# A change to a kernel

A Trainium2 kernel in raw Bass. Each change is traced through the code before it is run; then its result is given, and at the end why.

## The inputs

From the reference program:

~~~python
D_MODEL = 1024
BATCH = 1
SEQ = 512
DEPTH = 2
N_MEM = 256
HEAD_DIM = 64
N_MEM_HEADS = 4
MEM_WIDTH = N_MEM_HEADS * HEAD_DIM
CONV_WIDTH = D_MODEL - MEM_WIDTH
CONV_K = 3
N_Q_HEADS = CONV_WIDTH // HEAD_DIM
N_KV_HEADS = 4
GROUP = N_Q_HEADS // N_KV_HEADS
Q_WIDTH = N_Q_HEADS * HEAD_DIM
KV_WIDTH = N_KV_HEADS * HEAD_DIM
A_PROJ = 3 * CONV_WIDTH + MEM_WIDTH
B_PROJ = Q_WIDTH + MEM_WIDTH
WINDOW = 128
BLOCK = 128
REL_BUCKETS = 32
REL_MAX_DIST = 128
D_FF = ((8 * D_MODEL + 3 * 256 - 1) // (3 * 256)) * 256
N_A = DEPTH // 2
N_B = DEPTH - N_A
EPS = 1e-5
DEPTH_2 = 1
NSA_HEADS = 8
NSA_KV_GROUPS = 2
NSA_HEAD_DIM = 64
NSA_WIDTH = NSA_HEADS * NSA_HEAD_DIM
NSA_KV_WIDTH = NSA_KV_GROUPS * NSA_HEAD_DIM
CMP_LEN = 32
CMP_STRIDE = 16
CMP_HIDDEN = 256
SEL_BLOCK = 64
SEL_TOPN = 16
WINDOW_2 = 512
Q_BLOCK = 128
ROPE_THETA = 500000.0
ROPE_DIM = NSA_HEAD_DIM // 4
RET_HEADS = 4
RET_QK_DIM = 128
RET_V_DIM = 256
RET_QK_WIDTH = RET_HEADS * RET_QK_DIM
RET_CHUNK = 128
def setup_inputs(seed=0):
    out = dict(first_inputs(seed))
    for name, value in second_inputs(seed + 1).items():
        if name != "x":
            out[name + "_2"] = value
    return out
def setup_inputs(seed=0):
    import zlib
    import numpy as np
    out = dict(_drawn_inputs(seed))
    spreads = {}
    factors = {'kv_norm': 4.045,
     'b_sinks': 6.336,
     'mem_norm': 7.334,
     'b_nsa_gate_2': 8.0,
     'cmp_pe_k_2': 64.0,
     'cmp_pe_v_2': 8.0}
    for name, (base, spread) in spreads.items():
        noise = np.random.default_rng([zlib.crc32(name.encode()), seed]).standard_normal(out[name].shape)
        drawn = base * np.exp(spread * noise) if base else spread * noise
        out[name] = __import__('jax').numpy.asarray(drawn.astype(out[name].dtype))
    for name, factor in factors.items():
        out[name] = (out[name] * factor).astype(out[name].dtype)
    return out
~~~

## The kernel

This version passes the check below. Parts that the changes do not touch are left out, as marked.

~~~python
import math
import concourse.bass as bass
import numpy as np
from concourse import mybir
F32 = mybir.dt.float32
R32 = mybir.dt.float32r
BF16 = mybir.dt.bfloat16
ACT = mybir.ActivationFunctionType
ALU = mybir.AluOpType
AX = mybir.AxisListType
P = 128
S = 512
D = 1024
KT = D // P
NMEM = 256
HD = 64
# ... lines 17 to 20 left out
CT = 6
RAW = 4
SLOT = HALF * P
# ... lines 24 to 42 left out
N_Q0 = 100
N_KV1 = 103
# ... lines 45 to 47 left out
N_FFN1 = 124
N_DOWN1 = 168
N_SECOND = 184
N_GATE = 194
N_RET = 195
N_ZN = 211
# ... lines 54 to 56 left out
N_FIN = 255
# ... lines 58 to 61 left out
FIRST_TILES = [6, 7, 0, 1, 2]
LATE_TILES = [3, 4, 5]
NCMP = 31
CLEN = 32
CSTRIDE = 16
GH = 4
# ... lines 68 to 72 left out
def out_index(n):
    return n if n <= N_DOWN0 else n - 8 if n <= N_DOWN1 else n - 16
def build(nc, a, out):
    K1 = 1024
    ROW = 2 * K1
# ... lines 78 to 80 left out
    main = [(base + ROW - 1) // ROW * ROW]
    first_row = main[0]
    g0 = (limit - 2 * FT * ROW) // ROW * ROW
    rest = [g0 + 2 * FT * ROW]
    def at(name, shape, dtype, offset):
        return nc.alloc_sbuf_tensor_at(name, shape, dtype, offset=offset)
    def sb(region, name, shape, dtype=F32):
        size = int(np.prod(shape[1:])) * (2 if dtype == BF16 else 4)
        t = at(name, shape, dtype, region[0])
        region[0] += (size + 31) // 32 * 32
        return t
# ... lines 92 to 94 left out
    raw = sb(main, "raw", [P, RAW, SLOT])
    w_hi = sb(main, "w_hi", [P, 2, SLOT], R32)
    w_lo = sb(main, "w_lo", [P, 2, SLOT], R32)
    tmp_at = main[0]
    tmp = sb(main, "tmp", [P, 4, S])
    rstd = sb(main, "rstd", [P, S])
    diag_at = main[0]
    diag_hi = sb(main, "diag_hi", [P, TB, P], R32)
    acc_at = main[0]
    acc = sb(main, "acc", [P, S])
    mk1_at = main[0]
    mk1 = sb(main, "mk1", [P, 2, NMEM])
    mv1 = sb(main, "mv1", [P, 2, NMEM])
    acc2 = sb(main, "acc2", [P, S])
    ahead = sb(main, "ahead", [P, S], BF16)
    ones_r = sb(main, "ones_r", [P, P], R32)
# ... lines 111 to 117 stand in the diff
    gains = sb(rest, "gains", [P, 8, KT])
    conv_w = sb(rest, "conv_w", [P, CT, 3])
# ... lines 120 to 122 left out
    kc = sb(rest, "kc", [P, 2 * NCMP])
# ... lines 124 to 178 left out
    qn = at("qn", [P, GH, S], F32, g0)
    ks = at("ks", [P, S], F32, g0 + 8 * K1)
    kw = at("kw", [P, S], F32, g0 + 10 * K1)
    windows = [at(f"windows{i}", [P, CLEN // 2, 2 * NCMP], F32, g0 + (12 + 8 * i) * K1) for i in range(2)]
    p_n = at("p_n", [P, 2, GH, S], F32, g0 + 12 * K1)
# ... lines 184 to 190 left out
    oa = at("oa", [P, GH, S], F32, g0 + 40 * K1)
    gate_rows = at("gate_rows", [2 * GW, 24], F32, g0 + 46 * K1)
# ... lines 193 to 199 stand in the diff
    vr = at("vr", [P, TB, RH * RDV], F32, g0 + 72 * K1)
    ya_hi = at("ya_hi", [P, GH, S], R32, g0)
    ya_lo = at("ya_lo", [P, GH, S], R32, g0 + 8 * K1)
# ... lines 203 to 217 left out
    ps = nc.alloc_psum_tensor("ps", [P, 8, S], F32)
    def sem(name):
        return nc.alloc_semaphore(name)
    raw_in = [sem(f"raw_in{i}") for i in range(RAW)]
    x_in = [sem(f"x_in{i}") for i in range(KT)]
    mem_in = sem("mem_in")
# ... lines 224 to 229 stand in the diff
    w_hi_ready = sem("w_hi_ready")
    w_lo_ready = sem("w_lo_ready")
    blk_done = sem("blk_done")
    lin_read = sem("lin_read")
# ... lines 234 to 246 left out
    a_lo_ready = sem("a_lo_ready")
    mem_hi_ready = sem("mem_hi_ready")
    mem_lo_ready = sem("mem_lo_ready")
    conv_step = sem("conv_step")
# ... lines 251 to 264 left out
    ym_lo_ready = sem("ym_lo_ready")
# ... lines 266 to 316 left out
    cmp_gelu = sem("cmp_gelu")
    cmp_turned = sem("cmp_turned")
# ... lines 319 to 324 stand in the diff
    gate_mm = sem("gate_mm")
    gate_ready = sem("gate_ready")
# ... lines 327 to 331 left out
    cm_pT = sem("cm_pT")
# ... lines 333 to 369 left out
        bank, at = SW_PLACE[s][g]
# ... lines 371 to 375 left out
    def late_width(n):
        return len(FIRST_TILES) * P if N_OUT1 <= n < N_OUT2 else len(LATE_TILES) * P if N_OUT2 <= n < N_FFN1 else KT * P
    NS = 16
    NS_FIRST, RT_FIRST = N_RET, N_ZN + 1
# ... lines 380 to 386 left out
    ROPE = {N_SECOND: (0, kcr[:]), **{N_SECOND + 4 + t: (0, qn[:, t, :]) for t in range(GH)},
# ... lines 388 to 394 left out
    ROPES, TURNS = sorted(ROPE), sorted(TURN)
# ... lines 396 to 424 left out
    def bank_of(n):
# ... lines 426 to 431 left out
        if n < N_QM1:
# ... lines 433 to 439 stand in the diff
            def load(n, slot, src, w):
                sp.wait_ge(w_lo_ready, n - (RAW - 1))
                sp.dma_start(raw[:, slot, 0:w], src).then_inc(raw_in[slot], 16)
            mid = KT * P // 2
            sp.dma_start(gains[:], a["gains"]).then_inc(gains_in, 16)
            for n in range(2):
                sp.dma_start(raw[:, n, 0:mid], a["w8"][n][:, 0:mid]).then_inc(first_in[n], 16)
            for k in range(1, KT):
                sp.dma_start(x[:, k, :], a["xT"][:, k, :]).then_inc(x_in[k], 16)
                if k == 3:
                    for n in range(2):
                        sp.dma_start(raw[:, n, mid:KT * P], a["w8"][n][:, mid:KT * P]).then_inc(raw_in[n], 16)
            for n in range(2, RAW):
                sp.dma_start(raw[:, n, 0:KT * P], a["w8"][n]).then_inc(raw_in[n], 16)
# ... lines 454 to 460 left out
            for dst, src in ((w2, "cmp_w2"), (masks, "masks")):
                sp.dma_start(dst[:], a[src]).then_inc(small2_in, 16)
# ... lines 463 to 470 left out
            for n in range(N_QM1, N_OUT1):
                load(n, n % RAW, a["w8"][n - N_QM1 + N_DOWN0], KT * P)
                if n == N_QM1 + 3:
                    sp.wait_ge(lin_read, out_index(N_QM1))
# ... lines 475 to 489 left out
            for n in range(N_SECOND, N_GATE):
                if n == N_SECOND + RAW:
                    sp.wait_ge(lin_read, out_index(N_SECOND))
# ... lines 493 to 503 left out
            with sp.Fori(0, (N_ZR - N_MA) // RAW, 1) as i:
                for j in (0, 2):
                    load(i * RAW + (N_MA + j), (N_MA + j) % RAW, a["w8b"][i * 2 + (B_MA + j // 2)], KT * P)
                    load(i * RAW + (N_MA + j + 1), (N_MA + j + 1) % RAW, a["w_nsa_o"][i * 2 + j // 2], GH * P)
# ... lines 508 to 510 left out
            sp.wait_ge(zl_ready, GH + KT)
# ... lines 512 to 517 left out
            sp.wait_ge(out_done, 16 * 2 * TB)
        @block.gpsimd
# ... lines 520 to 525 stand in the diff
                pool.memset(acc[:], 0.0).then_inc(acc_ready, 1)
                pool.wait_ge(acc_ready, SQUARES * v + 1)
# ... lines 528 to 534 left out
            def power(v, tiles=TB):
                pool.wait_ge(norm_var, v + 1)
                pool.wait_ge(half_ready, 1)
                pool.tensor_tensor(rs[:, 0:tiles], var[:, 0:tiles], half[:, 0:tiles], ALU.pow)\
# ... lines 539 to 570 left out
                pool.wait_ge(acc2_ready, k + 1)
                pool.tensor_tensor(acc2[:], acc2[:], sq2[:, k % 2, :], ALU.add).then_inc(acc2_ready, 1)
# ... lines 573 to 578 stand in the diff
                pool.wait_ge(lin_read, out_index(n) + 1)
                pool.tensor_tensor(dst, strip_of(n), (rope_n, rope_r)[kind][:, 0, :], ALU.mult)\
# ... lines 581 to 595 left out
        def _(act):
            act.dma_start(x[:, 0, :], a["xT"][:, 0, :]).then_inc(x_in[0], 16)
            def split(n, w, slot=None, raw_slot=None, count=None):
                slot = n % 2 if slot is None else slot
                raw_slot = n % RAW if raw_slot is None else raw_slot
                act.wait_ge(raw_in[raw_slot], 16 * (n // RAW + 1) if count is None else count)
                if not isinstance(n, int) or n >= 2:
                    act.wait_ge(blk_done, n - 1)
                act.activation(w_hi[:, slot, 0:w], raw[:, raw_slot, 0:w], ACT.Copy)\
                    .then_inc(w_hi_ready, 1)
            def square(v, k, slot, src, cols=S, first=False):
# ... lines 607 to 611 left out
                act.activation(sq[:, slot, 0:cols], src, ACT.Square).then_inc(sq_ready, 1)
# ... lines 613 to 615 left out
            def spread(v, dst, cols=S):
                act.wait_ge(norm_spread, v + 1)
                act.activation(dst, ps[:, stat_bank, 0:cols], ACT.Copy).then_inc(rstd_ready, 1)
# ... lines 619 to 641 left out
            def mem_evac(layer, t, r):
# ... lines 643 to 646 left out
                act.activation(pT[:, r, 1, :], ps[:, 7, :], ACT.Copy).then_inc(mem_pT1, 1)
            def mem_out(layer, t):
                act.wait_ge(mem_pv, 2 * layer + t + 1)
                dst = ym_hi[:, t, :] if layer else y_hi[:, CT + t, :]
                act.activation(dst, ps[:, mem_out_bank[layer], :], ACT.Copy).then_inc(ym_hi_ready, 1)
            act.wait_ge(ones_ready, 1)
            act.activation(half[:], ones[:, 0:TB], ACT.Copy, scale=-0.5).then_inc(half_ready, 1)
            mid = KT * P // 2
            def first_half(n):
                act.wait_ge(first_in[n], 16)
                act.activation(w_hi[:, n, 0:mid], raw[:, n, 0:mid], ACT.Copy).then_inc(first_hi, 1)
            def second_half(n):
                act.wait_ge(raw_in[n], 16)
                act.activation(w_hi[:, n, mid:KT * P], raw[:, n, mid:KT * P], ACT.Copy).then_inc(w_hi_ready, 1)
# ... lines 661 to 670 left out
            act.wait_ge(raw_in[2], 16)
            act.activation(third_hi[:], raw[:, 2, 0:KT * P], ACT.Copy).then_inc(w_hi_ready, 1)
# ... lines 673 to 682 left out
            def conv_out(i):
                act.wait_ge(conv_step, 5 * i + 5)
                act.activation(y_hi[:, i, :], y_s[:], ACT.Copy).then_inc(yc_hi_ready, 1)
            for n in range(N_QM0, N_OUT0 + 1):
# ... lines 687 to 702 left out
                if n == 4:
                    act.wait_ge(table_mm, 1)
                    act.activation(table[:], ps[0:12, 6, 0:NREL], ACT.Copy, scale=-1.0).then_inc(table_ready, 1)
                    act.wait_ge(small_in, 16 * 4)
                    act.activation(sinks[:], sinks[:], ACT.Copy, scale=-1.0).then_inc(sinks_ready, 1)
                if n == 3:
                    spread(V_MIX0, rstd[:])
                if n in (3, 4, 5):
                    for k in ((0, 1, 2, 3), (4, 5), (6, 7))[n - 3]:
                        square(V_MEM, k, k % 2, memx[:, k, :], NMEM, first=k < 2)
# ... lines 713 to 717 left out
                    mem_out(0, MEM_AT[0][n - MEM_LAG[0]])
            act.wait_ge(table_ready, 1)
# ... lines 720 to 726 stand in the diff
                    for j in range(2):
                        n = i * 4 + (n0 + 2 * j)
# ... lines 729 to 731 left out
                        count = (i + (r0 + 1 + j)) * 16
                        m = i * 2 + j
                        if first and j == 0:
                            split(n + 2, w, 0, 2, count)
                            spread(v, rstd[:])
                            split(n + 3, w, 1, 3, count)
# ... lines 738 to 742 left out
                        act.activation(g_hi[:, m, :], tmp[:, 2 * j + 1, :], ACT.Copy).then_inc(g_hi_ready, 1)
# ... lines 744 to 749 left out
            def down(n0, q0, v, g, r0):
                def body(i, first=False, last=False):
                    for j in range(2):
                        n = i * 4 + (n0 + 2 * j)
                        w = KT * P if last and j else SLOT
                        count = (i + (r0 + 1 + (1 if j else 0))) * 16
# ... lines 756 to 765 left out
            act.wait_ge(lin_read, out_index(N_QM1))
# ... lines 767 to 777 left out
            def sw_evac(u, s):
# ... lines 779 to 781 left out
                tiles = sw_unit(u)[2] // P
                act.activation(pT_sw[s][:, 0:tiles, :], ps[:, 6:6 + tiles, 0:GROUP * P], ACT.Copy)\
                    .then_inc(sw_pT, 1)
            def sw_out(u):
                hp, b, _, _ = sw_unit(u)
                act.wait_ge(sw_pv, u + 1)
                act.activation(y_hi[:, GROUP * hp:GROUP * hp + GROUP, b * P:(b + 1) * P],
                               ps[:, 1, 0:GROUP * P].rearrange("p (g t) -> p g t", g=GROUP),
                               ACT.Copy).then_inc(ys_hi_ready, 1)
# ... lines 791 to 816 left out
            act.wait_ge(lin_read, out_index(N_SECOND))
            act.dma_start(rope_n[:], a["rope"][0]).then_inc(rope_in, 16)
            act.dma_start(rope_r[:], a["rope"][1]).then_inc(rope_in, 16)
            def ns_exps(u):
                keys = ns_unit(u)[3]
                for j in range(GH):
                    act.wait_ge(ns_max, GH * u + j + 1)
# ... lines 824 to 826 left out
            def ns_normalise(u):
                keys = ns_unit(u)[3]
                act.wait_ge(ns_den, 2 * u + 2)
                act.wait_ge(ns_exp, GH * u + GH)
# ... lines 831 to 833 left out
            def ns_evac(u, js):
                b, jp, br, keys = ns_unit(u)
                if u:
                    act.wait_ge(ns_pv, u)
                for j in js:
                    act.wait_ge(ns_turned, GH * u + j + 1)
                    act.activation(pT_n[:, 0:b + 1, j * P:(j + 1) * P],
                                   ps[:, 6 + j % 2, 0:keys].rearrange("p (c t) -> p c t", t=P), ACT.Copy)\
                        .then_inc(ns_pTa, 1)
# ... lines 843 to 849 left out
            def ret_evac(h):
                act.wait_ge(rt_turned, 2 * h + 2)
                act.activation(ob[h // 2][:, h % 2 * 2 + 1, :], ps[:, 7, :], ACT.Copy).then_inc(rt_ob1, 1)
            def gate_split():
                by_tile = w_hi[:, N_GATE % 2, 0:2 * GW * KT].rearrange("p (k h c) -> p k h c", k=KT, h=2)
                act.wait_ge(raw_in[N_GATE % RAW], 16 * (N_GATE // RAW + 1))
                act.wait_ge(blk_done, N_GATE - 1)
                act.activation(by_tile[:, :, 0, :],
                               raw[:, N_GATE % RAW, 0:GW * KT].rearrange("p (k c) -> p k c", k=KT), ACT.Copy)\
                    .then_inc(w_hi_ready, 1)
            def last_split(n):
                act.wait_ge(raw_in[n % RAW], 16 * (n // RAW + 1))
                act.wait_ge(blk_done, N_FIN)
                act.activation(last_hi[:, n % 2], raw[:, n % RAW, 0:KT * P], ACT.Copy).then_inc(w_hi_ready, 1)
            def gate_strip(n, func):
                e = gated_index(n)
                act.wait_ge(lin_read, out_index(n) + 1)
                act.activation(tmp[:, e % 4, :], tmp[:, e % 4, :], func).then_inc(gated, 1)
            def rounded(i, src, dst):
                act.wait_ge(prod_ready, i + 1)
                act.activation(dst, src, ACT.Copy).then_inc(zh_ready, 1)
# ... lines 871 to 889 left out
            for n in range(N_SECOND, N_END):
# ... lines 891 to 911 left out
                if n in (N_SECOND + 4, N_SECOND + 5):
                    for m in on_tensor(n):
                        act.wait_ge(turn_mm, turned_before(m)[1] + 1)
                        act.activation(TURN[m], ps[:, turn_bank(m), :].rearrange("p (b f) -> p b f", b=TB),
                                       ACT.Copy).then_inc(turn_ready, 1)
# ... lines 917 to 934 left out
                if n == RT_FIRST - 1:
                    act.wait_ge(ns_turned, GH * NS)
# ... lines 937 to 939 left out
            act.wait_ge(zl_ready, GH + 2 * KT)
# ... lines 941 to 946 left out
        def _(dve):
            def split(n, w, slot=None, raw_slot=None):
                slot = n % 2 if slot is None else slot
                raw_slot = n % RAW if raw_slot is None else raw_slot
                dve.wait_ge(w_hi_ready, n + 1)
                dve.tensor_tensor(w_lo[:, slot, 0:w], raw[:, raw_slot, 0:w],
                                  w_hi[:, slot, 0:w].bitcast(F32), ALU.subtract).then_inc(w_lo_ready, 1)
            def operand(k, g, count):
                dve.wait_ge(a_hi_ready, count)
                dve.scalar_tensor_tensor(a_lo[:, k, :], x[:, k, :], gains[:, g, bass.ds(k, 1)],
                                         a_hi[:, k, :].bitcast(F32), ALU.mult, ALU.subtract)\
                    .then_inc(a_lo_ready, 1)
# ... lines 959 to 962 left out
            def diagonal(v, tiles=TB, rs=rs):
# ... lines 964 to 966 left out
                dve.tensor_copy(rs_hi[:, 0:tiles], rs[:, 0:tiles]).then_inc(norm_part, 1)
# ... lines 968 to 976 left out
            def scaled(n, bank, dst, factor=None):
                dve.wait_ge(blk_done, n + 1)
# ... lines 979 to 983 left out
            def memory_scaled(n, bank, dst):
                dve.wait_ge(blk_done, n + 1)
                dve.tensor_tensor(dst, ps[:, bank, 0:NMEM], rmem[:], ALU.mult).then_inc(lin_read, 1)
            def residual(k, n, bank):
                dve.wait_ge(blk_done, n + 1)
# ... lines 989 to 1008 left out
            def mem_out(layer, t):
                dve.wait_ge(ym_hi_ready, 2 * layer + t + 1)
                hi, lo = (ym_hi[:, t, :], ym_lo[:, t, :]) if layer else (y_hi[:, CT + t, :], y_lo[:, CT + t, :])
                dve.tensor_tensor(lo, ps[:, mem_out_bank[layer], :], hi.bitcast(F32), ALU.subtract)\
                    .then_inc(ym_lo_ready, 1)
            mid = KT * P // 2
            def first_half(n):
                dve.wait_ge(first_hi, n + 1)
                dve.tensor_tensor(w_lo[:, n, 0:mid], raw[:, n, 0:mid], w_hi[:, n, 0:mid].bitcast(F32),
                                  ALU.subtract).then_inc(first_lo, 1)
            def second_half(n):
                dve.wait_ge(w_hi_ready, n + 1)
                dve.tensor_tensor(w_lo[:, n, mid:KT * P], raw[:, n, mid:KT * P],
                                  w_hi[:, n, mid:KT * P].bitcast(F32), ALU.subtract).then_inc(w_lo_ready, 1)
            def first_square(k):
                dve.wait_ge(sq_ready, k + 1)
                dve.wait_ge(acc_ready, 1 + k)
                dve.tensor_tensor(acc[:], acc[:], sq[:, k % 2, :], ALU.add).then_inc(acc_ready, 1)
            def mem_low(k):
                dve.wait_ge(mem_hi_ready, k + 1)
                dve.scalar_tensor_tensor(mem_lo[:, k, :], memx[:, k, :], gains[:, G_MEM, k:k + 1],
                                         mem_hi[:, k, :].bitcast(F32), ALU.mult, ALU.subtract)\
                    .then_inc(mem_lo_ready, 1)
            for k in range(KT):
# ... lines 1033 to 1036 left out
                if k == 3:
                    second_half(0)
# ... lines 1039 to 1047 stand in the diff
                    .then_inc(yc_lo_ready, 1)
            def convolve_now(n, i):
                dve.wait_ge(lin_read, n + 1)
# ... lines 1051 to 1058 stand in the diff
                                             ALU.mult, ALU.add).then_inc(conv_step, 1)
            def convolve_gate(n, i):
                dve.wait_ge(lin_read, n + 1)
                dve.tensor_tensor(y_s[:], y_s[:], u_s[:], ALU.mult).then_inc(conv_step, 1)
            def l0_epilogue(n):
                bank = bank_of(n)
                if n < N_CONV0:
                    scaled(n, bank, qm0[:, n, :], SCALE)
# ... lines 1067 to 1081 left out
                elif what == 1:
                    scaled(n, bank, v_s[:])
                    convolve_now(n, i)
                    if i:
                        convolve_back(i)
# ... lines 1087 to 1095 left out
                    .then_inc(mv_ready, 1)
            for n in range(N_QM0, N_OUT0 + 1):
# ... lines 1098 to 1104 stand in the diff
                        l0_epilogue(m)
                if n == 9:
# ... lines 1107 to 1112 left out
                if N_CONV < n < N_OUT0:
                    split(n + 1, KT * P)
                if n - MEM_LAG[0] in MEM_AT[0]:
                    mem_evac(0, MEM_AT[0][n - MEM_LAG[0]], 1)
                if n >= 4 and n not in (6, 7, 8):
                    l0_epilogue(n - 1)
# ... lines 1119 to 1124 stand in the diff
                        mem_low(k)
                if n == 2:
# ... lines 1127 to 1234 left out
            def sw_out(u):
                hp, b, _, _ = sw_unit(u)
                dve.wait_ge(ys_hi_ready, u + 1)
                dve.tensor_tensor(y_lo[:, GROUP * hp:GROUP * hp + GROUP, b * P:(b + 1) * P],
                                  ps[:, 1, 0:GROUP * P].rearrange("p (g t) -> p g t", g=GROUP),
                                  y_hi[:, GROUP * hp:GROUP * hp + GROUP, b * P:(b + 1) * P].bitcast(F32),
                                  ALU.subtract).then_inc(ys_lo_ready, 1)
# ... lines 1242 to 1255 left out
            for n in range(N_QM1, N_OUT2 + 1):
# ... lines 1257 to 1280 left out
                if n > N_QM1 and n != N_QM1 + 2 and n not in SW_AT:
                    split(n + 1, late_width(n + 1))
# ... lines 1283 to 1289 left out
                    mem_out(1, MEM_AT[1][n - 2])
                if n - 1 in SW_AT:
# ... lines 1292 to 1302 stand in the diff
            dve.wait_ge(gain_ready, 1)
            down(N_DOWN1, G_PRE, 4 * KT)
            def rotate(n):
                kind, i = ROPE[n][0], turned_before(n)[0]
                dve.wait_ge(rope_in, 16 * 2)
                if kind:
                    dve.wait_ge(lin_read, out_index(n) + 1)
                    first = sum(ROPE[m][0] == 0 for m in ROPES)
                    dve.wait_ge(rope_ready, max(first, i - 1))
                    src, sin, dst = strip_of(n), rope_r[:, 1, :], rot_r[:, i % 2, :]
                    dve.tensor_tensor(dst[0:HD], src[HD:P], sin[HD:P], ALU.mult)
                    dve.tensor_tensor(dst[HD:P], src[0:HD], sin[0:HD], ALU.mult).then_inc(rope_sin, 1)
                    return
                dve.wait_ge(lin_read, out_index(n) + 1)
# ... lines 1317 to 1322 left out
            def gate_split():
                by_tile = w_hi[:, N_GATE % 2, 0:2 * GW * KT].rearrange("p (k h c) -> p k h c", k=KT, h=2)
                dve.wait_ge(w_hi_ready, N_GATE + 1)
                dve.tensor_tensor(by_tile[:, :, 1, :],
                                  raw[:, N_GATE % RAW, 0:GW * KT].rearrange("p (k c) -> p k c", k=KT),
                                  by_tile[:, :, 0, :].bitcast(F32), ALU.subtract).then_inc(w_lo_ready, 1)
# ... lines 1329 to 1332 left out
            def windows_of(i, g, odd):
                if i == 0:
                    dve.wait_ge(rope_ready, 1)
                else:
                    dve.wait_ge(lin_read, out_index(N_SECOND + 1) + 1)
# ... lines 1338 to 1341 left out
                src = bass.AP(tensor=rows.tensor, offset=rows.offset + odd,
# ... lines 1343 to 1380 left out
            def ns_maxima(u):
# ... lines 1382 to 1385 left out
                if u >= 2:
                    dve.wait_ge(ns_turned, GH * (u - 1))
# ... lines 1388 to 1391 left out
            def ns_normalise(u):
                b, jp, br, keys = ns_unit(u)
                dve.wait_ge(ns_exp, GH * u + GH)
# ... lines 1395 to 1405 left out
            def ns_evac(u):
                b, jp, br, keys = ns_unit(u)
                if u:
                    dve.wait_ge(ns_pv, u)
                dve.wait_ge(ns_turned, GH * u + 1)
                dve.tensor_copy(pT_n[:, 0:b + 1, 0:P], ps[:, 6, 0:keys].rearrange("p (c t) -> p c t", t=P))\
                    .then_inc(ns_pTd, 1)
# ... lines 1413 to 1419 stand in the diff
                else:
# ... lines 1421 to 1438 left out
            def ret_norm(h):
# ... lines 1440 to 1442 left out
                for ic in range(TB):
                    dve.tensor_scalar(on[:, ic, :], ret_bank(ic), bn2[:, h % 2, ic, 0:1],
                                      bn2[:, h % 2, ic, 1:2], ALU.subtract, ALU.mult).then_inc(rt_norm, 1)
# ... lines 1446 to 1448 left out
            def left_over(i, src, hi, lo):
                dve.wait_ge(zh_ready, i + 1)
                dve.tensor_tensor(lo, src, hi.bitcast(F32), ALU.subtract).then_inc(zl_ready, 1)
            def epilogue(n):
# ... lines 1453 to 1457 left out
                elif n == N_GATE:
                    dve.wait_ge(blk_done, n + 1)
# ... lines 1460 to 1484 left out
                elif n < N_ZR:
# ... lines 1486 to 1488 left out
                    else:
                        dve.wait_ge(blk_done, n + 1)
                        dve.wait_ge(gated, e + 1)
                        dve.tensor_tensor(merged[:, i, :], t, ps[:, bank, :], ALU.mult).then_inc(lin_read, 1)
                elif n < N_FIN:
# ... lines 1494 to 1496 left out
                    else:
                        dve.wait_ge(blk_done, n + 1)
# ... lines 1499 to 1503 left out
            for n in range(N_SECOND, N_END):
                if n == N_SECOND + 3:
# ... lines 1506 to 1514 stand in the diff
                if RT_FIRST + 1 <= n < RT_FIRST + 1 + RH:
                    ret_statistics(n - RT_FIRST - 1)
                if NS_FIRST < n < NS_FIRST + NS:
                    ns_maxima(n - NS_FIRST)
                if n == NS_FIRST + 1:
# ... lines 1520 to 1522 left out
                elif N_SECOND < n < N_END - 3 and n != N_MA + 1:
                    split(n + 1, width(n + 1))
                if N_END - 3 <= n < N_END - 1:
                    m = n + 1
                    dve.wait_ge(w_hi_ready, m + 1)
                    dve.tensor_tensor(last_lo[:, m % 2], raw[:, m % RAW, 0:KT * P],
                                      last_hi[:, m % 2].bitcast(F32), ALU.subtract).then_inc(w_lo_ready, 1)
# ... lines 1530 to 1570 left out
                if n == N_SECOND + 9:
                    dve.wait_ge(cmp_turned, 1)
                    dve.tensor_copy(hid[:].rearrange("p i m c -> p (i m c)"), ps[:, 7, 0:8 * NCMP])\
                        .then_inc(cmp_hid, 1)
                if n == N_GATE:
                    dve.wait_ge(cmp_mm, 1)
                    dve.wait_ge(kc_clear, 1)
                    for g in range(2):
# ... lines 1579 to 1585 stand in the diff
                if NS_FIRST < n < NS_FIRST + NS:
                    ns_normalise(n - NS_FIRST)
# ... lines 1588 to 1613 left out
                post_add(b)
        @block.tensor
# ... lines 1616 to 1624 stand in the diff
                    order = [k for k in order if k not in late[2]] + late[2]
# ... lines 1626 to 1631 stand in the diff
                    wh, wl = wh[:, k * rows:(k + 1) * rows], wl[:, k * rows:(k + 1) * rows]
                    a_h, a_l = tiles[k] if tiles else (hi[:, k0 + k, 0:cols], lo[:, k0 + k, 0:cols])
                    pe.matmul(o, wh, a_h, start=start and at == 0, stop=False)
                    pe.matmul(o, wh, a_l, start=False, stop=False)
                    ins = pe.matmul(o, wl, a_h, start=False, stop=stop and at == kt - 1)
                    if at == kt - 1:
                        ins.then_inc(blk_done, 1)
                    if aside:
                        aside(at)
            def first_strips():
                for k in range(KT):
                    for n in range(2):
                        hi_in, lo_in = (first_hi, first_lo) if k < KT // 2 else (w_hi_ready, w_lo_ready)
# ... lines 1645 to 1649 left out
                        if k == 0 or n:
                            pe.wait_ge(a_lo_ready, k + 1)
# ... lines 1652 to 1654 left out
                        else:
                            pe.wait_ge(lo_in, n + 1)
                            pe.matmul(o, wl, a_hi[:, k, :], start=False, stop=False)
                            pe.wait_ge(a_lo_ready, k + 1)
                            ins = pe.matmul(o, wh, a_lo[:, k, :], start=False, stop=k == KT - 1)
                        if k == KT - 1:
                            ins.then_inc(blk_done, 1)
# ... lines 1662 to 1675 left out
            def mem_scores_of(layer, t):
# ... lines 1677 to 1679 left out
                if layer == 0 and t:
                    pe.wait_ge(ym_lo_ready, 1)
                if layer:
                    pe.wait_ge(lin_read, out_index(N_QM1 + 1) + 1)
# ... lines 1684 to 1701 left out
            def mem_values(layer, t):
                w, pT, mv = 2 * layer + t, (pmT0, pmT1)[layer], (mv0, mv1)[layer]
                pe.wait_ge(mem_pT0, 2 * w + 2)
# ... lines 1705 to 1710 stand in the diff
                                        mv[:, c, t * P + HD * r:t * P + HD * r + HD], pT[:, r, c, :],
                                        start=(c == 0), stop=(c == 1))
                ins.then_inc(mem_pv, 1)
            def mem_beside(layer, n, at):
                if at == 0 and n in MEM_AT[layer]:
                    mem_scores_of(layer, MEM_AT[layer][n])
                late = 2 * (n == N_KV1)
                if at == 1 + late and n - MEM_LAG[layer] in MEM_AT[layer]:
                    mem_turn(layer, MEM_AT[layer][n - MEM_LAG[layer]], 1)
# ... lines 1720 to 1728 stand in the diff
                if n > N_CONV:
                    mem_beside(0, n, at)
# ... lines 1731 to 1734 left out
            for n in range(N_CONV0, N_OUT0):
# ... lines 1736 to 1765 left out
                else:
                    strip(n, a_hi, a_lo, bank_of(n), third=n == N_CONV0,
                          aside=lambda at, n=n: begin_beside(n, at))
            def out_phase(n0, late):
                for m in range(KT):
                    n = n0 + m
                    pe.wait_ge(lin_read, out_index(n) - 1)
                    strip(n, y_hi, y_lo, out_bank(n), late=None if m else late)
            def out_late(n0):
                for m in range(KT):
                    n = n0 + m
                    pe.wait_ge(lin_read, out_index(n) - 1)
                    strip(n, y_hi, y_lo, out_bank(n), kt=len(LATE_TILES),
                          tiles=[(y_hi[:, k, :], y_lo[:, k, :]) for k in LATE_TILES])
            def ffn(n0, v, q0, count):
                def body(i, first=False):
                    for j in range(4):
                        n = i * 4 + (n0 + j)
                        if first and j == 1:
                            sums(v)
                        if first and j == 2:
                            spread(v)
# ... lines 1788 to 1794 stand in the diff
            def down(layer, n0, q0):
                with pe.Fori(0, KT // 2, 1) as i:
                    for j in range(2):
                        n = i * 4 + (n0 + 2 * j)
                        pe.wait_ge(lin_read, i * 2 + (q0 + j - 1))
                        pe.wait_ge(g_lo_ready, FT * layer + HALF)
                        strip(n, g_hi, g_lo, j, kt=HALF, slot=0, stop=False)
                        pe.wait_ge(g_lo_ready, FT * (layer + 1))
                        strip(n + 1, g_hi, g_lo, j, kt=HALF, k0=HALF, slot=1, start=False)
            pe.wait_ge(yc_lo_ready, CT - 1)
            pe.wait_ge(ym_lo_ready, 2)
            out_phase(N_OUT0, (yc_lo_ready, CT, [CT - 1]))
            ffn(N_FFN0, V_FFN0, out_index(N_FFN0), KT)
            down(0, N_DOWN0, out_index(N_DOWN0))
            def sw_scores_of(u):
# ... lines 1810 to 1814 left out
                pe.wait_ge(lin_read, out_index(N_Q1 + GROUP - 1 if hp else N_Q0 + GROUP - 1) + 1)
# ... lines 1816 to 1839 left out
            def sw_values(u):
# ... lines 1841 to 1845 left out
                else:
                    pe.wait_ge(ym_lo_ready, 4)
# ... lines 1848 to 1869 left out
            for n in range(N_QM1, N_OUT2):
                if n == N_QM1 + 1:
                    sums(V_MIX1)
                if n in (N_Q0 + 2, N_OUT1):
                    if n == N_OUT1:
                        pe.wait_ge(lin_read, out_index(N_KV1 + 1) + 1)
                        pe.wait_ge(sw_pT, NSW)
                    else:
                        pe.wait_ge(lin_read, out_index(N_KV0 + 1) + 1)
                        pe.wait_ge(mem_pT1, 6)
# ... lines 1880 to 1885 stand in the diff
                    if n - 2 == N_QM1 + 5:
                        pe.wait_ge(vn_ready, 1)
# ... lines 1888 to 1893 left out
                if last:
                    pe.wait_ge(lin_read, out_index(last[-1]) + 1)
                if n == N_KV1:
                    pe.wait_ge(mem_exp, 32)
                beside = lambda at, n=n: l1_beside(n, at, KT)
                if n >= N_OUT1:
                    if n == N_OUT1:
                        pe.wait_ge(ym_lo_ready, 4)
                    kt = len(FIRST_TILES)
                    strip(n, y_hi, y_lo, bank_of(n), kt=kt,
                          tiles=[(y_hi[:, k, :], y_lo[:, k, :]) if k < CT else (ym_hi[:, k - CT, :], ym_lo[:, k - CT, :])
                                 for k in FIRST_TILES],
                          late=(ys_lo_ready, TB, [2, 3, 4]) if n == N_OUT1 else None,
                          aside=lambda at, n=n: l1_beside(n, at, kt - 1))
# ... lines 1908 to 1915 left out
            def turn(n):
                pe.wait_ge(lin_read, out_index(n) + 1)
# ... lines 1918 to 1957 left out
            def cmp_scores(h):
                bank = (1, 7)[h]
                if h == 0:
                    pe.wait_ge(cmp_ready, 3)
                    pe.wait_ge(lin_read, out_index(N_SECOND + 9) + 1)
# ... lines 1963 to 1973 left out
            def ns_scores_of(u):
                b, jp, br, keys = ns_unit(u)
                if u:
                    pe.wait_ge(ns_max, GH * u)
# ... lines 1978 to 2001 left out
            def ns_values(u):
# ... lines 2003 to 2013 left out
                if br:
                    pe.wait_ge(cm_pT, u // 2 + 1)
# ... lines 2016 to 2054 left out
            def gates_of(n):
                slot, bank = n % 2, bank_of(n)
                pe.wait_ge(w_lo_ready, n + 1)
# ... lines 2058 to 2071 left out
            def final_tile(i, b, h):
                slot = (N_FIN + i) % 2
# ... lines 2074 to 2132 left out
            for n in range(N_SECOND, N_END):
# ... lines 2134 to 2209 left out
                else:
                    strip(n, a_hi, a_lo, bank_of(n), ready=(a_lo_ready, 4 * KT) if n == N_SECOND else None,
                          aside=beside_gates if n == NS_FIRST else beside_cmp if n == N_SECOND + 8 else
# ... lines 2213 to 2220 left out
def relative_onehot():
    exact, count, far = 16, 32, 128
# ... lines 2223 to 2331 left out
~~~

## The check

Each version is built for the chip and then run in the instruction-level simulator with its race detector on. The run must end, and the outputs must be finite and agree with the reference within bounds. A version can fail by a data race, a semaphore race, a deadlock, NaN or inf, wrong values, a read of memory that it has not written, or a refusal by the build. The simulator fills memory that was never written with NaN and refuses most reads of bytes that still belong to an earlier tile.

## Change 1, to the kernel above

~~~diff
--- before.py
+++ after.py
@@ -111,7 +111,7 @@
     w2 = sb(main, "w2", [P, 2, 2, HD])
     ident = sb(main, "ident", [P, P])
     masks = sb(main, "masks", [P, P + TB * NCMP], BF16)
-    vc = sb(main, "vc", [NCMP, 2, HD])
+    vc = sb(main, "vc", [P, 2, HD])
     ones = sb(lead, "ones", [P, P])
     gate_n = sb(lead, "gate_n", [P, TB, 24])
     hid = sb(lead, "hid", [P, 2, 2, 2 * NCMP])
@@ -193,7 +193,7 @@
     gate_b = at("gate_b", [1, 24 * TB], F32, g0 + 47 * K1)
     hidT = at("hidT", [2 * NCMP, 2, 256], F32, g0 + 16 * K1)
     p_c = at("p_c", [P, 2, GH * 2, 2, NCMP], F32, g0 + 48 * K1)
-    pT_c = at("pT_c", [NCMP, GH * P], F32, g0 + 52 * K1)
+    pT_c = at("pT_c", [P, GH * P], F32, g0 + 52 * K1)
     w1 = at("w1", [P, 2, CLEN // 2, 256], F32, g0 + 56 * K1)
     qr = at("qr", [P, RH, S], F32, g0 + 56 * K1)
     kr = at("kr", [P, RH, S], F32, g0 + 64 * K1)
@@ -224,6 +224,8 @@
     gains_in = sem("gains_in")
     const_in = sem("const_in")
     first_in = [sem(f"first_in{i}") for i in range(2)]
+    half_hi = sem("half_hi")
+    half_lo = sem("half_lo")
     first_hi = sem("first_hi")
     first_lo = sem("first_lo")
     small_in = sem("small_in")
@@ -319,6 +321,8 @@
     cmp_hid = sem("cmp_hid")
     cmp_mm = sem("cmp_mm")
     kc_clear = sem("kc_clear")
+    vc_clear = sem("vc_clear")
+    pT_c_clear = sem("pT_c_clear")
     cmp_ready = sem("cmp_ready")
     x1_ready = sem("x1_ready")
     gate_in = sem("gate_in")
@@ -433,7 +437,7 @@
             return n % 2
         if n < N_QM1 + 4:
             return (0, 1, 6, 1)[n - N_QM1]
-        return 5 if n >= N_KV1 and n % 2 else 0
+        return 1 if n == N_Q0 + 2 else 5 if n >= N_KV1 and n % 2 else 0
     with nc.Block() as block:
         @block.sync
         def _(sp):
@@ -520,6 +524,7 @@
         def _(pool):
             pool.memset(ones[:], 1.0).then_inc(ones_ready, 1)
             pool.memset(kc[:], 0.0).then_inc(kc_clear, 1)
+            pool.memset(vc[:], 0.0).then_inc(vc_clear, 1)
             def clear(v):
                 if v:
                     pool.wait_ge(norm_spread, v)
@@ -573,6 +578,8 @@
             power(V_LAST)
             pool.wait_ge(norm_var, V_PRE + 1)
             pool.tensor_tensor(rs2[:], var[:], half[:], ALU.pow).then_inc(norm_pow, 1)
+            pool.wait_ge(lin_read, out_index(N_SECOND))
+            pool.memset(pT_c[:], 0.0).then_inc(pT_c_clear, 1)
             for i, n in enumerate(m for t in range(N_SECOND, N_END) for m in handled(t) if m in ROPE):
                 kind, dst = ROPE[n]
                 pool.wait_ge(rope_in, 16 * 2)
@@ -720,7 +727,15 @@
             act.dma_start(scratch, table[:].unsqueeze(1).to_broadcast([12, COPIES, NREL])).then_inc(table_out, 16)
             def out_phase(n0, v, g):
                 for n in range(n0 + 1, n0 + KT + 1):
-                    split(n + 1, late_width(n + 1))
+                    if n + 1 == N_FFN1:
+                        act.wait_ge(raw_in[N_FFN1 % RAW], 16 * (N_FFN1 // RAW + 1))
+                        act.wait_ge(blk_done, N_FFN1 - 1)
+                        act.activation(w_hi[:, N_FFN1 % 2, 0:mid], raw[:, N_FFN1 % RAW, 0:mid], ACT.Copy)\
+                            .then_inc(half_hi, 1)
+                        act.activation(w_hi[:, N_FFN1 % 2, mid:KT * P], raw[:, N_FFN1 % RAW, mid:KT * P], ACT.Copy)\
+                            .then_inc(w_hi_ready, 1)
+                    else:
+                        split(n + 1, late_width(n + 1))
                     residual(n - 1 - n0, out_index(n - 1), v, g, (n - 1 - n0) % 2, first=n - 1 - n0 < 2)
             def ffn(layer, n0, v, q0, r0):
                 def body(i, first=False, last=False):
@@ -1039,9 +1054,11 @@
                     second_half(1)
             dve.wait_ge(w_hi_ready, 3)
             dve.tensor_tensor(third_lo[:], raw[:, 2, 0:KT * P], third_hi[:].bitcast(F32), ALU.subtract)                .then_inc(w_lo_ready, 1)
-            for k in range(KT):
+            for k in range(KT - 2):
                 first_square(k)
             split(3, KT * P)
+            for k in range(KT - 2, KT):
+                first_square(k)
             def conv_low(i):
                 dve.wait_ge(yc_hi_ready, i + 1)
                 dve.tensor_tensor(y_lo[:, i, :], y_s[:], y_hi[:, i, :].bitcast(F32), ALU.subtract)\
@@ -1051,8 +1068,8 @@
                 dve.tensor_tensor(v_s[:], v_s[:], u_s[:], ALU.mult).then_inc(conv_step, 1)
                 dve.wait_ge(conv_step, 5 * i + 1)
                 dve.tensor_scalar(y_s[:], v_s[:], conv_w[:, i, 2:3], None, ALU.mult).then_inc(conv_step, 1)
-            def convolve_back(i):
-                for back in (1, 2):
+            def convolve_back(i, taps=(1, 2)):
+                for back in taps:
                     dve.wait_ge(conv_step, 5 * i + 1 + back)
                     dve.scalar_tensor_tensor(y_s[:, back:S], v_s[:, 0:S - back],
                                              conv_w[:, i, 2 - back:3 - back], y_s[:, back:S],
@@ -1098,7 +1115,7 @@
                 if n in (3, 4, 5, 9):
                     split(n + 1, KT * P)
                 if n == 5:
-                    convolve_back(0)
+                    convolve_back(0, (1,))
                 if n == 3:
                     dve.wait_ge(rstd_ready, 1)
                     for m in range(3):
@@ -1119,6 +1136,7 @@
                 if (6 <= n <= N_CONV and n != 9) or n == N_OUT0:
                     split(n + 1, KT * P)
                 if n == 6:
+                    convolve_back(0, (2,))
                     convolve_gate(N_CONV0 + 2, 0)
                 if n == 1:
                     for k in range(KT // 2):
@@ -1292,11 +1310,19 @@
                     sw_out(SW_AT[n - 1])
             for m in range(KT):
                 residual(m, N_OUT2 + m, out_bank(N_OUT2 + m))
-                if m < KT - 1:
+                if m < KT - 2:
                     split(N_OUT2 + m + 2, late_width(N_OUT2 + m + 2))
-                if m > 2:
+                if 2 < m < KT - 2:
                     operand(m - 3, G_FFN1, 3 * KT + m - 2)
-            for k in range(KT - 3, KT):
+                if m == KT - 2:
+                    slot, src = N_FFN1 % 2, N_FFN1 % RAW
+                    dve.wait_ge(half_hi, 1)
+                    dve.tensor_tensor(w_lo[:, slot, 0:mid], raw[:, src, 0:mid], w_hi[:, slot, 0:mid].bitcast(F32),
+                                      ALU.subtract).then_inc(half_lo, 1)
+                    dve.wait_ge(w_hi_ready, N_FFN1 + 1)
+                    dve.tensor_tensor(w_lo[:, slot, mid:KT * P], raw[:, src, mid:KT * P],
+                                      w_hi[:, slot, mid:KT * P].bitcast(F32), ALU.subtract).then_inc(w_lo_ready, 1)
+            for k in range(KT - 5, KT):
                 operand(k, G_FFN1, 3 * KT + k + 1)
             split(N_FFN1 + 1, late_width(N_FFN1 + 1))
             ffn(1, N_FFN1, V_FFN1, out_index(N_FFN1))
@@ -1413,7 +1439,8 @@
             def cmp_evac(u):
                 if ns_unit(u)[2]:
                     dve.wait_ge(cm_turned, u // 2 + 1)
-                    dve.tensor_copy(pT_c[:], ps[0:NCMP, 6, :]).then_inc(cm_pT, 1)
+                    dve.wait_ge(pT_c_clear, 1)
+                    dve.tensor_copy(pT_c[0:NCMP, :], ps[0:NCMP, 6, :]).then_inc(cm_pT, 1)
             def ret_mask(h):
                 if h == 0:
                     dve.wait_ge(decay_in, 16)
@@ -1506,9 +1533,11 @@
                     dve.wait_ge(rstd_ready, V_LAST + 1)
                     epilogue(N_SECOND)
                     epilogue(N_SECOND + 1)
+                if n == NS_FIRST + 1:
+                    ns_evac(0)
                 if n >= N_SECOND + 3:
                     epilogue(n - 1)
-                if NS_FIRST < n <= NS_FIRST + NS:
+                if NS_FIRST + 1 < n <= NS_FIRST + NS:
                     ns_evac(n - 1 - NS_FIRST)
                 if n == N_MA + 1:
                     split(n + 1, width(n + 1))
@@ -1579,7 +1608,8 @@
                         rows = slice(HD * g, HD * g + HD)
                         dve.tensor_copy(kc[rows, g * NCMP:(g + 1) * NCMP], ps[rows, 4, 256:256 + NCMP])\
                             .then_inc(cmp_ready, 1)
-                    dve.tensor_copy(vc[:], ps[0:NCMP, 7, 256:256 + P].rearrange("p (g d) -> p g d", g=2))\
+                    dve.wait_ge(vc_clear, 1)
+                    dve.tensor_copy(vc[0:NCMP], ps[0:NCMP, 7, 256:256 + P].rearrange("p (g d) -> p g d", g=2))\
                         .then_inc(cmp_ready, 1)
                 if n == NS_FIRST + 1:
                     cmp_normalise()
@@ -1616,9 +1646,9 @@
         def _(pe):
             def strip(n, hi, lo, bank, kt=KT, k0=0, cols=S, slot=None, start=True, stop=True,
                       ready=None, rows=P, late=None,
-                      aside=None, tiles=None, third=False):
+                      aside=None, tiles=None, third=False, halves=False):
                 slot = n % 2 if slot is None else slot
-                pe.wait_ge(w_lo_ready, n + 1)
+                pe.wait_ge(half_lo, 1) if halves else pe.wait_ge(w_lo_ready, n + 1)
                 o = ps[0:rows, bank, 0:cols]
                 order = list(range(kt))
                 if late:
@@ -1626,6 +1656,8 @@
                 for at, k in enumerate(order):
                     if late and k == late[2][0]:
                         pe.wait_ge(late[0], late[1])
+                    if halves and k == kt // 2:
+                        pe.wait_ge(w_lo_ready, n + 1)
                     if ready:
                         pe.wait_ge(ready[0], ready[1] + k + 1)
                     wh, wl = (third_hi, third_lo) if third else (w_hi[:, slot], w_lo[:, slot])
@@ -1705,6 +1737,7 @@
                 pe.wait_ge(mem_pT1, 2 * w + 2)
                 if layer and t:
                     pe.wait_ge(ym_lo_ready, 3)
+                    pe.wait_ge(lin_read, out_index(N_Q0 + 2) + 1)
                 for c in range(2):
                     for r in range(2):
                         ins = pe.matmul(ps[HD * r:HD * r + HD, mem_out_bank[layer], :],
@@ -1720,9 +1753,9 @@
                 if at == 5 + late // 2 and n - MEM_LAG[layer] in MEM_AT[layer]:
                     mem_values(layer, MEM_AT[layer][n - MEM_LAG[layer]])
             def begin_beside(n, at):
-                if n == 3 and at == 0:
+                if n == 3 and at == 1:
                     sums(V_MIX0)
-                if n == 3 and at == 6:
+                if n == 3 and at == 7:
                     spread(V_MIX0)
                 if n == 9 and at == 3:
                     spread(V_MEM, 2)
@@ -1788,7 +1821,8 @@
                         if not first:
                             pe.wait_ge(lin_read, i * 4 + (q0 + j - 3))
                         strip(n, a_hi, a_lo, j, slot=j % 2,
-                              ready=(a_lo_ready, count) if first and j == 0 else None)
+                              ready=(a_lo_ready, count) if first and j == 0 else None,
+                              halves=first and j == 0 and n0 == N_FFN1)
                 body(0, first=True)
                 with pe.Fori(1, FT // 2, 1) as i:
                     body(i)
@@ -1880,6 +1914,8 @@
                     for b in range(TB):
                         ins = pe.transpose(ps[:, 7, b * P:(b + 1) * P], vT[:, b * P:(b + 1) * P], ident[:])
                     ins.then_inc(v_turned, 1)
+                if n == N_Q0 + 2:
+                    pe.wait_ge(ym_lo_ready, 3)
                 if n - 2 in MEM_AT[1]:
                     pe.wait_ge(lin_read, out_index(N_QM1 + 3) + 1)
                     pe.wait_ge(rstd_ready, V_MIX1 + 1)
~~~

### Trace

1. Hunks in order.
- `vc` and `pT_c` grow from 31 to 128 partitions, with the same bytes per partition.
- New semaphores: `half_hi`, `half_lo`, `vc_clear`, `pT_c_clear`.
- `bank_of(N_Q0 + 2)` moves from bank 0 to bank 1.
- Pool: memset of `vc` at the start; memset of `pT_c` after `lin_read >= out_index(N_SECOND)`.
- ACT `out_phase`: the split of strip N_FFN1 is done in two halves.
- DVE: `split(3)` moves ahead of the last two `first_square` calls.
- DVE: `convolve_back` gets `taps`. Tap 1 stays at n == 5 and tap 2 moves to n == 6, before `convolve_gate`. Buffers `y_s`, `v_s`; semaphores `conv_step`, `lin_read`.
- DVE: out-phase residual/operand order changes, with the half split of N_FFN1.
- DVE: `cmp_evac` and the `vc` copy get waits and row slices; `ns_evac(0)` moves ahead of the epilogue.
- PE: `strip` gets `halves`; `mem_values` and strip N_Q0+2 get waits; `sums`/`spread` move by one `at`.

2. Sizes. `vc` takes 2*64*4 = 512 bytes per partition before and after. `pT_c` takes 512*4 = 2048 bytes at g0+52K. `p_c` holds 2*8*2*31*4 = 3968 bytes from 48K, ending below 52K, and `w1` starts at 56K. With FT = 22, `g_hi`/`g_lo` would span g0 to g0+88K, so the memset must follow layer 1's down phase. `lin_read >= out_index(184) = 168` comes after residuals, each of which waits on `blk_done`, so those PE reads have ended. Some allocations in this region are left out. Does DVE write before the clear? `dve.wait_ge(pT_c_clear, 1)` and `dve.wait_ge(vc_clear, 1)` close both.

3. Bank 1 for n = 102. Its earlier users are strips 97 and 99 and layer 1's memory output. Is t = 0's output read before strip 102 writes? `pe.wait_ge(ym_lo_ready, 3)` is met only after DVE's `mem_out(1, 0)`, which itself waits for ACT's read. Could that wait hang? Strip 102 already waited for `mem_pT1` >= 6, that is 2*2+2, so t = 0 was turned in an earlier strip, and its values follow at `at == 5` there. For t = 1, `lin_read >= out_index(102) + 1` guards the overwrite. Where DVE's `epilogue(102)` stands against `mem_out(1, 1)` is in left-out lines. The later `pe.wait_ge(ym_lo_ready, 4)` guards the sliding-window output.

4. N_FFN1 = 124 in halves. ACT waits `raw_in[0] >= 16*32` and `blk_done >= 123`, then writes columns 0:512 (`half_hi`) and 512:1024 (`w_hi_ready` to 125). DVE does both remainders at m == 6. Splits for m = 0..5 cover 118..123, so `w_lo_ready` still rises once per strip. PE starts on `half_lo`; k = 0..3 read columns 0..511, and k == 4 waits `w_lo_ready >= 125`. Operands: m = 3, 4, 5 give k = 0, 1, 2, then `range(3, 8)` gives the rest, with counts 3*KT+k+1. `half_lo` follows residual 6 on DVE, where the full split stood. This closes.

5. `split(3)` after squares 0..5. It waits `w_hi_ready >= 4`. Can ACT be stuck in squares 6 and 7? They reuse `sq` slots 0 and 1, last read by adds 4 and 5, and both adds are already issued on DVE. If ACT splits first, it needs `blk_done >= 2`, which depends on earlier DVE work. No cycle appears in either order, with ACT's exact lines left out.

6. `sums` at 1 and `spread` at 7 in strip 3: `at` runs 0..7 and `aside(at)` is called each time, so both still fire. They keep their order on PE.

7. Convolution of i = 0. Steps and `conv_step` values: product gives 1; `y_s` scaled gives 2; tap 1 waits 2 and gives 3; tap 2 waits 3 and gives 4; gate gives 5. The gate is
`dve.wait_ge(lin_read, n + 1)` then `dve.tensor_tensor(y_s[:], y_s[:], u_s[:], ALU.mult)`.
It has no `conv_step` wait. With N_CONV0 = 2 it is called as `convolve_gate(4, 0)`, so it waits `lin_read >= 5`.

8. Who raises `lin_read` to 5, and when? At n = 3 epilogues 0, 1, 2 run; `if n >= 4 and n not in (6, 7, 8): l0_epilogue(n - 1)` runs epilogue 3 at n = 4 and epilogue 4 at n = 5. Before the change both taps ran at n = 5, ahead of epilogue 4. The increment to 5 came from an instruction queued behind tap 2 on in-order DVE, so the gate's wait also covered tap 2's write of `y_s`.

9. After the change, n = 5 issues tap 1 and then epilogue 4, so `lin_read` reaches 5 before tap 2 is issued. At n = 6 the order is `split(7)`, tap 2, gate. Tap 2 writes `y_s[:, 2:512]` and raises `conv_step` to 4. The next DVE instruction, the gate, reads and rewrites `y_s[:]` behind a wait already satisfied. Is there another wait between them? `convolve_gate` is printed whole, and the diff puts the two calls on adjacent lines. None exists.

10. Does DVE order protect this? The Trainium skill's VectorE page says the per-op DRAIN does not make a same-engine read-after-write safe, and that a tail just written is read stale unless there is a semaphore or an intervening op. Here there is neither. For i > 0 in the passing code, `convolve_now` and the taps each wait on a semaphore for the instruction just ahead, which is the same hazard guarded. So the write by tap 2 and the read by the gate are unordered.

11. `ns_evac(0)` before `epilogue(n - 1)` at n = 196: it waits `ns_turned >= 1`. PE's turning of unit 0 might depend on that epilogue through its bank, in lines left out; the printed lines do not show a cycle. The other units keep their place.

12. Ranking. The `y_s` hazard of steps 7 to 10 occurs near the beginning, in layer 0, and is present on every schedule, because the gate's wait is met before tap 2 is issued. The possible hazards in steps 3 and 11 come later and depend on unseen lines. The forecast is that the race detector stops the run at the first gate's access to `y_s`.

Verdict before the run: it fails with a data race (chance of passing: 6 in 100).

### Result

The version failed with a data race.

~~~text
RaceCondition: Single-core race (core 0)
READ(y_s_102) without proper synchronization with prior op WRITE(y_s_102) which is DVE instruction #48, but this READ is only synchronized with DVE instructions through #46.
Prior Instruction I-2892 : DVE TensorScalarPtr wait:S[conv_step]>=3 out=[dt.float32@y_s_102_set+2:[[512, 128], [1, 510]]] in=[dt.float32@v_s_101_set:[[512, 128], [1, 510]], dt.float32@conv_w_72_set:[[18, 128], [1, 1]], dt.float32@y_s_102_set+2:[[512, 128], [1, 510]]] op0=AluOpType.mult reverse0=False op1=AluOpType.add reverse1=False apply_transpose=False is_tensor_scalar_addr=False is_scalar_tensor_tensor=True is_tensor_tensor_scan=False negate_second_output=False  update:S[conv_step]++1
Current Instruction I-2894 : DVE TensorTensor wait:S[lin_read]>=5 out=[dt.float32@y_s_102_set:[[512, 128], [1, 512]]] in=[dt.float32@y_s_102_set:[[512, 128], [1, 512]], dt.float32@u_s_100_set:[[512, 128], [1, 512]]] op=AluOpType.mult  update:S[conv_step]++1
~~~

## Trying a fix

Steps 7 to 10 found this fault. Instruction I-2892 is tap 2, the prior write of `y_s`. Instruction I-2894 is `convolve_gate(4, 0)`, whose `lin_read` >= 5 covers DVE only through #46, not write #48. The gate must wait for `conv_step` >= 4.

~~~diff
--- before.py
+++ after.py
@@ -1076,4 +1076,5 @@
                                              ALU.mult, ALU.add).then_inc(conv_step, 1)
             def convolve_gate(n, i):
+                dve.wait_ge(conv_step, 5 * i + 4)
                 dve.wait_ge(lin_read, n + 1)
                 dve.tensor_tensor(y_s[:], y_s[:], u_s[:], ALU.mult).then_inc(conv_step, 1)
~~~

Tap 2 raises `conv_step` to 5 * i + 4, so the new wait orders its write before the gate's access. Product, scale and both taps supply that count, and the gate itself gives 5 * i + 5, so it should not hang, though the later call sites are left out. The remaining risk is a hidden second fault at the bank change for strip N_Q0 + 2 or the earlier `ns_evac(0)`. A pass is likely. Chance of passing: 84 in 100.

The patched version passed the check.

The run confirms that the added wait clears the reported race and that no second fault shows in the simulator; the patched version was not run on a chip. The patch cures the fault and keeps tap 2 at n == 6. For i = 0 it gives up no overlap that was sound, since the gate needs tap 2's `y_s`. No hunk of the change was tested alone.

## Why change 1 failed

A wait on a count covers a write only if the awaited increment is ordered after that write. Before the change, the instruction that raised `lin_read` to the gate's count was queued on DVE behind both taps, so the gate's wait covered them although it names neither. That followed from where the taps stood, not from a wait on the taps.

The pair has no wait between it on a chip either, and the Trainium skill's VectorE page says that the DRAIN does not make such a read safe. Its stale tail was measured with a `tensor_copy` of only the tail of a tile just written. The gate reads `y_s` from its first column, so that measurement does not show that this gate reads stale values.

The trace in hindsight. The forecast was right. Steps 7 to 10 decided it and hold, with step 9 giving the order. Step 3 rested on the unseen place of `epilogue(102)`, step 5 on left-out ACT lines and step 11 on unseen PE lines. The patched version keeps all of those hunks and passed, so none of these doubts is a fault in the simulator's check.

To carry over. When an instruction is moved later on the same engine, check whether a following reader's wait covered it only because the awaited increment was queued behind it. On VectorE such a reader needs a wait that is met only after the moved write has completed, whether the increment comes from that write or from something ordered after it, or an explicit drain between the two.
